# A change to a kernel

A Trainium2 kernel in Tile. Each change is traced through the code before it is run; then its result is given, and at the end why.

## The inputs

From the reference program:

~~~python
D_MODEL = 1024
BATCH = 1
SEQ = 256
DEPTH = 2
CHUNK = 64
N_A_LAYERS = DEPTH // 2
N_B_LAYERS = DEPTH - N_A_LAYERS
RWKV_HEAD = 64
RWKV_HEADS = D_MODEL // RWKV_HEAD
DECAY_LORA = 64
A_LORA = 64
GATE_LORA = 160
LNX_EPS = 64e-5
DA_HEAD_DIM = 64
DA_HEADS = D_MODEL // (2 * DA_HEAD_DIM)
DA_V_DIM = 2 * DA_HEAD_DIM
ROPE_DIM = DA_HEAD_DIM // 4
ROPE_THETA = 500000.0
Q_BLOCK = 128
SUBLN_EPS = 1e-5
D_FF = ((8 * D_MODEL + 3 * 256 - 1) // (3 * 256)) * 256
NORM_EPS = 1e-6
DEPTH_2 = 1
GRID_W = 64
CTX_LEN = 256
HG_DIM = 128
HG_WIDTH = D_MODEL // 2
HG_HEADS = HG_WIDTH // HG_DIM
MLP_WIDTH = D_MODEL - HG_WIDTH
MLP_HEADS = 4
MLP_DIM = MLP_WIDTH // MLP_HEADS
MLP_CHUNK = 128
SCAN_CHUNK = 32
MIX_WIDTH = HG_WIDTH + MLP_WIDTH
PROJ_WIDTH = 5 * HG_WIDTH + 2 * MLP_WIDTH
D_FF_2 = 2816
CONV_W = 3
EPS = 1e-6
_drawn_inputs = setup_inputs
def setup_inputs(seed=0):
    out = dict(first_inputs(seed))
    for name, value in second_inputs(seed + 1).items():
        if name != "x":
            out[name + "_2"] = value
    return out
def setup_inputs(seed=0):
    import zlib
    import numpy as np
    out = dict(_drawn_inputs(seed))
    spreads = {}
    factors = {'rw_w1': 3.411,
     'rw_w2': 3.428,
     'rw_lnx_w': 4.044,
     'kv_g': 3.62,
     'k_norm_g': 5.536,
     'da_q_norm_g': 5.339,
     'da_lam_q2': 3.422,
     'da_subln_g': 5.789,
     'ctx_2': 8.0,
     'c_ctx_2': 8.0,
     'b_ada_2': 3.47,
     'norm_mix_2': 2.689,
     'norm_ffn_2': 2.844,
     'hg_norm_2': 6.037,
     'sgu_norm_g_2': 4.995,
     'sgu_norm_b_2': 8.0,
     'b_spatial_2': 5.621,
     'conv_b_2': 8.0}
    for name, (base, spread) in spreads.items():
        noise = np.random.default_rng([zlib.crc32(name.encode()), seed]).standard_normal(out[name].shape)
        drawn = base * np.exp(spread * noise) if base else spread * noise
        out[name] = __import__('jax').numpy.asarray(drawn.astype(out[name].dtype))
    for name, factor in factors.items():
        out[name] = (out[name] * factor).astype(out[name].dtype)
    return out
~~~

## The kernel

This version passes the check below. Parts that the changes do not touch are left out, as marked.

~~~python
import math
from contextlib import ExitStack
import numpy as np
import concourse.bass as bass
import concourse.tile as tile
from concourse import mybir
F32 = mybir.dt.float32
F32R = mybir.dt.float32r
I32 = mybir.dt.int32
AF = mybir.ActivationFunctionType
ALU = mybir.AluOpType
AX = mybir.AxisListType.X
P = 128
T = 256
D = 1024
NF = 22
EPS = 1e-6
LNX_EPS = 64e-5
SUBLN_EPS = 1e-5
DECAY_C = math.exp(-0.5)
LAM_INIT = 0.8 - 0.6 * math.exp(-0.3 * 1)
def _cols(v):
    return np.ascontiguousarray(v.reshape(-1, P).T)
class _Pack:
    def __init__(self):
        self.parts, self.at, self.n = [], {}, 0
    def add(self, name, a):
        a = np.asarray(a, np.float32).reshape(P, -1)
        self.at[name] = (self.n, a.shape[1])
        self.parts.append(a)
        self.n += a.shape[1]
def _const_pack():
# ... lines 33 to 42 left out
    half = 8
    inv = np.power(500000.0, -np.arange(0, 16, 2, dtype=np.float32) / 16).astype(np.float32)
    ang = (np.arange(T, dtype=np.float32)[:, None] * inv[None]).astype(np.float32)
    cos, sin = np.cos(ang).reshape(2, P, half), np.sin(ang).reshape(2, P, half)
    k.add("rcos", np.concatenate([cos, cos], 2).transpose(1, 0, 2))
    k.add("rsin", np.concatenate([-sin, sin], 2).transpose(1, 0, 2))
    return k
def _level_pack():
    k = _Pack()
    p, c = np.arange(P)[:, None], np.arange(P)[None, :]
    s, t = p % 32, np.arange(32)[None, :]
    for m in (8, 4, 2, 1):
        k.add(f"lev{m}", (s // (2 * m) == t // (2 * m)) & (s // m != t // m))
    k.add("in16", s // 16 == t // 16)
    tri = [p > c, p < c, np.ones((P, P), bool)]
    return np.concatenate(tri, 1), np.concatenate(k.parts, 1), k.at
def _fm_chunks(w):
    d, f = w.shape
    return np.ascontiguousarray(w.reshape(d // P, P, f // P, P).transpose(2, 1, 0, 3)).reshape(f // P, P, -1)
def _tm_chunks(w):
    d, f = w.shape
    return np.ascontiguousarray(
        w.reshape(d // 256, 2, P, f // 512, 512).transpose(3, 0, 2, 1, 4)).reshape(-1, P, 1024)
def _gu_chunks(w):
    d, f2 = w.shape
    return np.ascontiguousarray(
        w.reshape(d // P, P, 2, f2 // 256, P).transpose(3, 2, 1, 0, 4)).reshape(-1, P, 1024)
def _down_chunks(w):
    return w.reshape(-1, P, w.shape[1])
def _layout(i):
    g = lambda n: np.asarray(i[n], np.float32)
    o = {}
    k = _const_pack()
# ... lines 76 to 81 left out
    for fb in range(8):
# ... lines 83 to 106 left out
    o["w_ak"], o["w_av"] = _tm_chunks(kv[:, :D]), _tm_chunks(kv[:, D:])
    o["w_aq"], o["w_ao"] = _tm_chunks(g("da_w_q")[0]), _tm_chunks(g("da_w_o")[0])
    o["arow"] = np.concatenate([g("k_norm_g")[:16], g("da_q_norm_g")[0, :16], g("da_lam_q1")[0], g("da_lam_q2")[0],
                                g("da_lam_k1")[0], g("da_lam_k2")[0]])[None]
# ... lines 111 to 125 left out
    for n, v in (("kn_g", g("k_norm_g")), ("qn_g", g("da_q_norm_g")[0])):
        k2.add(n, np.tile(np.concatenate([np.ones(16, np.float32), v[16:]]), 2))
# ... lines 128 to 131 left out
    k2.add("bsp", g("b_spatial_2")[0].T)
    k2.add("taps", g("conv_w_2")[0].reshape(9, NF, P).transpose(2, 1, 0))
    k2.add("convb", _cols(g("conv_b_2")[0]))
    o["cst2"] = np.concatenate(k2.parts, 1)
# ... lines 136 to 138 left out
NRAW = 5
NHI = 3
def body(ctx, tc, a, at, dbg=None):
    nc = tc.nc
    V, S, G, PE = nc.vector, nc.scalar, nc.gpsimd, nc.tensor
    uid = [0]
    def nm(s):
        uid[0] += 1
        return f"{s}_{uid[0]}"
    class Pool:
        def __init__(self, name, side="left", psum=False):
            kind = dict(space=bass.MemoryType.PSUM) if psum else dict(side=side)
            self.cm = tc.tile_pool(name=name, bufs=1, reuse_waits="tile", **kind)
            self.p = self.cm.__enter__()
        def __call__(self, tag, n=1024, bufs=1, dt=F32):
            return self.p.tile([P, n], dt, tag=tag, name=nm(tag), bufs=bufs)
        def close(self):
            self.cm.__exit__(None, None, None)
# ... lines 157 to 161 left out
    def bank(tag, pool=pt, bufs=2):
        return pool(tag, 512, bufs)
    scr = [sx]
    def scratch(tag, n, bufs):
        return scr[0](tag, n, bufs)
    def small(s, n):
        return scratch("s32", 32, 12)[:, :n]
    def dump(name, *aps):
        if dbg is not None and name in dbg:
            w = dbg[name].shape[1] // len(aps)
            for i, ap in enumerate(aps):
                nc.sync.dma_start(dbg[name][:, i * w:(i + 1) * w], ap)
    class FMt:
        def __init__(self, pool, tag, dt=F32):
            self.t = [pool(tag, 1024, 2, dt) for _ in range(2)]
            self.v = [t_.rearrange("p (k c) -> p k c", k=4) for t_ in self.t]
        def k(self, i):
            return self.v[i // 4][:, i % 4]
        def sl(self, b, t):
            return self.v[b][:, :, t * P:(t + 1) * P]
    def pairHL(pool, tag):
        return FMt(pool, tag + "h", F32R), FMt(pool, tag + "l", F32R)
    def bc(ap, shape):
        return ap.to_broadcast(shape)
    def hs(ap, d):
        return ap.rearrange("p (h d) -> p h d", d=d)
    def tmt(pool, tag):
        return [pool(tag, 1024, 2) for _ in range(2)]
    cst = cp("cst", a["cst"].shape[1])
    xres = [cp(f"xres{t}") for t in range(2)]
    for t in range(2):
        nc.sync.dma_start(xres[t], a["x"][:, t])
    nc.scalar.dma_start(cst, a["cst"])
    def C(n):
        o, w = at[n]
        return cst[:, o:o + w]
    ident = C("ident")
    mhalf = cp("mhalf", 32)
    G.memset(mhalf, -0.5)
    def fetch(dram, i):
        raw = wp("raw", 1024, NRAW)
        nc.sync.dma_start(raw, dram[i])
        return raw
    def wside(name, n=1024, rows=P):
        t_ = wp("raw", 1024, NRAW)
        nc.scalar.dma_start(t_[:rows, :n], a[name])
        return t_[:, :n]
    def sub(eng, out, raw, hi):
        (eng or V).tensor_tensor(out=out, in0=raw, in1=hi.bitcast(F32), op=ALU.subtract)
    def split(raw, hi, lo, eng=None):
        S.copy(hi, raw)
        sub(eng, lo, raw, hi)
    def stream(dram, i, k, eng=None):
        raw = fetch(dram, i)
        hi, lo = wp("hi", 1024, NHI, F32R), wp("lo", 1024, NHI, F32R)
        split(raw, hi, lo, eng)
        return [w.rearrange("p (k c) -> p k c", k=k) for w in (hi, lo)]
    def mm(out, l, r, start=True, stop=True):
        PE.matmul(out, lhsT=l, rhs=r, start=start, stop=stop, skip_group_check=True)
    def mm3(out, lh, ll, rh, rl, start, stop):
        mm(out, lh, rh, start, False)
        mm(out, lh, rl, False, False)
        mm(out, ll, rh, False, stop)
    def tr4(src, tag="tr", by=None):
        ps = bank(tag)
        for j in range(4):
            o, s_ = ps[:, j * P:(j + 1) * P], src[:, j * P:(j + 1) * P]
            if by is None:
                PE.transpose(o, s_, ident)
            else:
                mm(o, s_, by)
        return ps
    def power(ms, n):
        r = small("rstd", n)
        G.tensor_tensor(out=r, in0=ms, in1=mhalf[:, :n], op=ALU.pow)
        return r
    def rstd(ss, n, scale, eps):
        ms = small("ms", n)
        V.tensor_scalar(out=ms, in0=ss, scalar1=scale, scalar2=eps, op0=ALU.mult, op1=ALU.add)
        return power(ms, n)
    RD = math.sqrt(D)
    def row_rstd(src):
        sq, ss, ms = scratch("sq", 512, 2), small("ss", 2), small("ms", 1)
        for n in range(2):
            S.activation(sq, src[:, n * 512:(n + 1) * 512], AF.Square, accum_out=ss[:, n:n + 1])
        V.scalar_tensor_tensor(out=ms, in0=ss[:, 0:1], scalar=EPS * D, in1=ss[:, 1:2], op0=ALU.add, op1=ALU.add)
        return power(ms, 1)
    def normT(src, t, *evacs, tag="tr"):
        r = row_rstd(src)
        dg = scratch("dg", P, 2)
        V.tensor_scalar(out=dg, in0=ident, scalar1=r, scalar2=RD, op0=ALU.mult, op1=ALU.mult)
        for b in range(2):
            ps = hs(tr4(src[:, b * 512:(b + 1) * 512], tag, dg), P)
            for ev in evacs:
                ev(t, b, ps)
    def gain_ev(hid, gain, shift=None):
        def ev(t, b, ps):
            hi, lo = hid[0].sl(b, t), hid[1].sl(b, t)
            if shift is not None:
                rw = hs(scratch("gr", 512, 2), P)
                V.tensor_tensor(out=rw, in0=ps, in1=bc(gain[:, 4 * b:4 * b + 4].unsqueeze(2), [P, 4, P]), op=ALU.mult)
                V.tensor_tensor(out=rw, in0=rw, in1=bc(shift[:, 4 * b:4 * b + 4].unsqueeze(2), [P, 4, P]), op=ALU.add)
                split(rw, hi, lo)
                return
            for j in range(4):
                g_ = gain[:, 4 * b + j:4 * b + j + 1]
                S.activation(hi[:, j], ps[:, j], AF.Copy, scale=g_)
                V.scalar_tensor_tensor(out=lo[:, j], in0=ps[:, j], scalar=g_, in1=hi[:, j].bitcast(F32),
                                       op0=ALU.mult, op1=ALU.subtract)
        return ev
    def tmT(src, t, hid, scale=None):
        for b in range(2):
            pj = hs(tr4(src[:, b * 512:(b + 1) * 512]), P)
            hi, lo = hid[0].sl(b, t), hid[1].sl(b, t)
            if scale is None:
                split(pj, hi, lo)
            else:
                S.activation(hi, pj, AF.Copy, scale=scale)
                V.scalar_tensor_tensor(out=lo, in0=pj, scalar=scale, in1=hi.bitcast(F32),
                                       op0=ALU.mult, op1=ALU.subtract)
    def ptm(jobs, hid, lag=2, eng=lambda m: None, acc_bank=lambda: bank("p")):
        xh, xl = hid
        steps = [(j, g) for j in range(len(jobs)) for g in range(4)]
        loaded, acc = {}, {}
        for i in range(len(steps) + lag):
            for t in range(2):
                m = i - lag * t
                if not 0 <= m < len(steps):
                    continue
                j, g = steps[m]
                w, c0, fin = jobs[j]
                if m not in loaded:
                    loaded[m] = stream(w, c0 + g, 2, eng(m))
                wh, wl = loaded[m]
                if g == 0:
                    acc[j, t] = acc_bank()
                for k in range(2):
                    kk = 2 * g + k
                    tk = slice(t * P, (t + 1) * P)
                    mm3(acc[j, t], xh.k(kk)[:, tk], xl.k(kk)[:, tk], wh[:, k], wl[:, k], kk == 0, kk == 7)
                if g == 3:
                    fin(t, acc[j, t])
    def pfm(w, i, hid, eng=lambda f: None):
        xh, xl = hid
        ps = bank("p")
        for f in range(2):
            wh, wl = stream(w, 2 * i + f, 8, eng(f))
            for k in range(8):
                mm3(ps[:, f * T:(f + 1) * T], wh[:, k], wl[:, k], xh.k(k), xl.k(k), k == 0, k == 7)
        return ps
    def add_res(n):
        def fin(t, ps):
            sl = xres[t][:, n * 512:(n + 1) * 512]
            V.tensor_tensor(out=sl, in0=sl, in1=ps, op=ALU.add)
        return fin
    H = [slice(0, 64), slice(64, 128)]
    F = [slice(0, T), slice(T, 2 * T)]
    SP, LP, EP = Pool("solve", "right"), Pool("loop", "right"), Pool("early", "right")
# ... lines 320 to 326 left out
    def ev_h(t, b, ps):
        V.tensor_tensor(out=h.sl(b, t), in0=ps, in1=bc(gm0[:, 4 * b:4 * b + 4].unsqueeze(2), [P, 4, P]), op=ALU.mult)
    for t in range(2):
        normT(xres[t], t, ev_h)
    for b in range(2):
        hv, dv = h.v[b], hh.v[b]
        V.tensor_scalar(out=dv[:, :, 0:1], in0=hv[:, :, 0:1], scalar1=-1.0, scalar2=None, op0=ALU.mult)
        V.tensor_tensor(out=dv[:, :, 1:T], in0=hv[:, :, 0:T - 1], in1=hv[:, :, 1:T], op=ALU.subtract)
    def mix(j, dst, eng=V):
        mu = C(f"mu{j}")
        for b in range(2):
            d_ = dst.v[b] if isinstance(dst, FMt) else hs(EP("mixr", 1024, 2), T)
            if eng is G:
                G.tensor_tensor(out=d_, in0=hh.v[b], in1=bc(mu[:, 4 * b:4 * b + 4].unsqueeze(2), [P, 4, T]), op=ALU.mult)
                G.tensor_tensor(out=d_, in0=d_, in1=h.v[b], op=ALU.add)
            else:
                for k in range(4):
                    kk = 4 * b + k
# ... lines 345 to 357 left out
    ps = bank("p")
# ... lines 359 to 366 left out
    ps = bank("p")
# ... lines 368 to 374 left out
    AP_, XP = Pool("state"), Pool("chain", "right")
# ... lines 376 to 378 left out
    V.tensor_scalar(out=omka, in0=ka, scalar1=-1.0, scalar2=1.0, op0=ALU.mult, op1=ALU.add)
    PR, MK, BT, MA, RB = [], [], [], [], []
# ... lines 381 to 387 left out
    Tin = tI.rearrange("p (t f c) -> p f c t", t=32, c=4)
    c4 = lambda t_: t_.rearrange("p (f c s) -> p f c s", f=2, s=64)
    for fp in range(4):
        f2 = slice(2 * fp, 2 * fp + 2)
        col = lambda v, f: v[:, 2 * fp + f:2 * fp + f + 1]
        tl = lambda: XP("t2", 512, 12)
        ps = pfm(a["w_k"], fp, xk)
        kps, rps = tl(), rT[fp]
# ... lines 396 to 409 left out
        G.tensor_tensor(out=sg, in0=cs, in1=sg, op=ALU.subtract)
        e1, e3, e2, kp, rk = tl(), tl(), tl(), tl(), tl()
        S.activation(e1, cs, AF.Exp, scale=-DECAY_C)
        S.activation(e3, cs, AF.Exp, scale=DECAY_C)
        S.activation(e2, sg, AF.Exp, scale=-DECAY_C)
# ... lines 415 to 418 left out
        V.tensor_tensor(out=kp, in0=kps, in1=kp, op=ALU.mult)
        G.tensor_tensor(out=al, in0=al, in1=e3, op=ALU.mult)
        G.tensor_tensor(out=rk, in0=rps, in1=kp, op=ALU.mult)
        prt = AP_("PR", 1024, 4).rearrange("p (f c j s) -> p f c j s", f=2, c=4, j=2)
        bkt = XP("BK").rearrange("p (f c j s) -> p f c j s", f=2, c=4, j=2)
        V.tensor_tensor(out=prt[:, :, :, 1, :], in0=c4(rps), in1=c4(e1), op=ALU.mult)
# ... lines 425 to 427 left out
        for hp in range(2):
            V.tensor_tensor(out=bkt[H[hp], :, :, 1 - hp, :], in0=c4(kp)[H[hp]], in1=c4(e3)[H[hp]], op=ALU.mult)
            for f in range(2):
                V.scalar_tensor_tensor(out=bkt[H[hp], f, :, hp, :], in0=c4(kps)[H[hp], f], scalar=col(kk_[H[hp]], f),
                                       in1=c4(al)[H[hp], f], op0=ALU.mult, op1=ALU.mult)
        ssps = bank("tr")
        for f in range(2):
            for t in range(2):
# ... lines 436 to 440 left out
        V.tensor_scalar(out=n2, in0=ssps[:, 0:8], scalar1=1e-24, scalar2=-1.0, op0=ALU.max, op1=ALU.mult)
# ... lines 442 to 450 left out
        for f in range(2):
            for jx in range(2):
                ps = bank("G1", xps)
                for c in range(4):
                    for hp in range(2):
                        o = hp if jx == 0 else 1 - hp
                        mm(ps[H[o], c * P:(c + 1) * P], bkt[H[hp], f, c, o],
                           prt[H[hp], f, c].rearrange("p j s -> p (j s)"))
                p4 = hs(ps, P)
                if jx:
                    V.tensor_tensor(out=mk[:, f], in0=p4, in1=m4, op=ALU.mult)
                else:
                    V.tensor_tensor(out=ma[:, f], in0=p4[:, :, 0:64], in1=m4[:, :, 0:64], op=ALU.mult)
                    V.tensor_tensor(out=rb[:, f], in0=p4[:, :, 64:], in1=m4[:, :, 64:], op=ALU.mult)
# ... lines 465 to 469 left out
        G.tensor_tensor(out=hs(bw, P), in0=bkt.rearrange("p f c j s -> p (f c) (j s)"),
                        in1=bc(wc[:, f2].rearrange("p f c -> p (f c)").unsqueeze(2), [P, 8, P]), op=ALU.mult)
# ... lines 472 to 488 left out
        V.tensor_tensor(out=tmp[:, s + 1:, 0:s], in0=bc(Ab[:, s + 1:, s:s + 1], shp),
                        in1=bc(Tb[:, s:s + 1, 0:s], shp), op=ALU.mult)
        V.tensor_tensor(out=Tb[:, s + 1:, 0:s], in0=Tb[:, s + 1:, 0:s], in1=tmp[:, s + 1:, 0:s], op=ALU.add)
    TT = [hs(VP("TT", 1024, 2), 64) for _ in range(2)]
    blk = lambda ap: ap.rearrange("p (f h v) -> p f h v", f=8, h=2)
    pair = lambda ap: ap.rearrange("p h v -> p (h v)")
    uvs = [blk(VP("uv", 1024, 4)) for _ in range(4)]
    for z in TT:
# ... lines 497 to 519 left out
    for i in range(4):
        ps = bank("tr")
        for f in range(2):
            fb = 2 * i + f
# ... lines 524 to 527 left out
        ps = bank("p")
# ... lines 529 to 535 left out
        V.tensor_tensor(out=bsl, in0=bsl, in1=hs(ps, T), op=ALU.mult)
# ... lines 537 to 539 left out
    V.tensor_tensor(out=T0, in0=T0, in1=bc(nsb.rearrange("p f c -> p (f c)").unsqueeze(1), [P, 32, 32]), op=ALU.mult)
    for qd in (1, 3, 0, 2):
        i, r = qd % 2, slice(32 * qd, 32 * qd + 32)
        for b in range(2):
            S.copy(TT[b][r, :, 32 * i:32 * i + 32], TX[r, :, 16 * b:16 * b + 16].rearrange("p t b -> p b t"))
    for st in range(2):
        ps2 = [bank("mg", tps) for _ in range(2)]
        for b in range(32):
            o = slice((b % 16) * 32, (b % 16) * 32 + 32)
            for hp in range(2):
                bh = hp * 64
                if st == 0:
                    mm(ps2[b // 16][bh + 32:bh + 64, o], MA[b // 8][bh:bh + 32, (b // 4) % 2, b % 4, 32:64],
                       T0[bh:bh + 32, :, b])
                else:
                    mm(ps2[b // 16][bh:bh + 32, o], V1[bh + 32:bh + 64, b], TT[b // 16][bh + 32:bh + 64, b % 16, 32:64])
        for b in range(2):
            ps = hs(ps2[b], 32)
            for hp in range(2):
                bh = hp * 64
                cpy = S.copy if hp else V.tensor_copy
                if st == 0:
                    cpy(V1[bh + 32:bh + 64, 16 * b:16 * b + 16], ps[bh + 32:bh + 64])
                else:
                    cpy(TT[b][bh:bh + 32, :, 32:64], ps[bh:bh + 32])
    tps.close()
    SP.close()
    YP, ZP, wps = Pool("yg", "right"), Pool("zt", "right"), Pool("wps", psum=True)
    Y = tmt(VP, "bvY")
# ... lines 569 to 571 left out
    S_, W_, U_ = (blk(z) for z in zt)
    Sw = hs(ZP("Sw", 512), 64)
    for c in range(4):
# ... lines 575 to 577 left out
        for fb in range(8):
            g, fl = fb // 4, fb % 4
            mm(pair(wv_[g][:, fl]), MK[fb // 2][:, fb % 2, c], pair(uv[:, fb]), fl == 0, False)
        for g in range(2):
# ... lines 582 to 596 left out
            if c < 3:
                Sp = bank("tr")
                spv = hs(Sp[:, :256], 64)
                for fl in range(4):
                    fb = 4 * g + fl
                    for hp in range(2):
                        mm(spv[H[hp], fl], BT[fb // 2][:, fb % 2, c, 64 * hp:64 * hp + 64], uv[:, fb, hp])
                for hp in range(2):
                    if c:
                        V.tensor_tensor(out=S_[H[hp], gs, hp], in0=spv[H[hp]], in1=Sw[H[hp], gs], op=ALU.add)
                    else:
                        V.tensor_copy(S_[H[hp], gs, hp], spv[H[hp]])
                    if c < 2:
                        G.tensor_tensor(out=Sw[H[hp], gs], in0=S_[H[hp], gs, hp],
                                        in1=bc(wc[H[hp], gs, c + 1:c + 2], [64, 4, 64]), op=ALU.mult)
            for hp in range(2):
                S.copy(U_[H[hp], gs, hp], uv[H[hp], gs, hp])
            for fl in range(4):
                fb = 4 * g + fl
                mm(pair(wv_[g][64:128, fl]), RB[fb // 2][:, fb % 2, c], pair(U_[:, fb]), False, True)
            S.copy(Y[t][K_, g * 512:(g + 1) * 512], W2[g][64:128])
    dump("Y", *Y)
    yg = pairHL(YP, "yg")
    for t in range(2):
        yt = Y[t]
        y64 = hs(yt, 64)
        mu, var = small("mu", 16), small("var", 16)
        V.tensor_reduce(out=mu, in_=y64, axis=AX, op=ALU.add)
        V.tensor_scalar(out=mu, in0=mu, scalar1=1.0 / 64, scalar2=None, op0=ALU.mult)
        V.tensor_tensor(out=y64, in0=y64, in1=bc(mu.unsqueeze(2), [P, 16, 64]), op=ALU.subtract)
        for b in range(2):
            sq = scratch("sq", 512, 2)
            S.activation(sq, yt[:, b * 512:(b + 1) * 512], AF.Square)
            V.tensor_reduce(out=var[:, 8 * b:8 * b + 8], in_=hs(sq, 64), axis=AX, op=ALU.add)
        rs = rstd(var, 16, 1.0 / 64, LNX_EPS)
        V.tensor_tensor(out=y64, in0=y64, in1=bc(rs.unsqueeze(2), [P, 16, 64]), op=ALU.mult)
        for b in range(2):
            pj, rw = hs(tr4(yt[:, b * 512:(b + 1) * 512]), P), hs(scratch("gr", 512, 2), P)
            V.tensor_tensor(out=rw, in0=pj, in1=gl.sl(b, t), op=ALU.mult)
            V.tensor_tensor(out=rw, in0=rw, in1=b1.sl(b, t), op=ALU.add)
            split(rw, yg[0].sl(b, t), yg[1].sl(b, t))
    wps.close()
    ZP.close()
    VP.close()
    AP_.close()
    ptm([(a["w_o"], 4 * n, add_res(n)) for n in range(2)], yg)
    YP.close()
    dump("x1", *xres)
    def ffn(gu, dn, gain, shift, hook, fin, extra=None, eng=lambda f: None):
        fp_, fps = Pool("ffn"), Pool("fps", psum=True)
        hh_, hl_ = hid = pairHL(fp_, "fh")
        for t in range(2):
            normT(xres[t], t, gain_ev(hid, gain, shift))
        acc = [bank("acc", fps, 4) for _ in range(4)]
        def down(fb, t, w, ah, al_):
            ts = slice(t * P, (t + 1) * P)
            for n in range(2):
                mm3(acc[2 * t + n], ah[:, ts], al_[:, ts], w[0][:, n], w[1][:, n], fb == 0, fb == NF - 1)
        pend = []
        for fb in range(NF):
            ps = bank("p")
            for f in range(2):
                wh, wl = stream(gu, 2 * fb + f, 8, eng(f))
                for k in range(8):
                    mm3(ps[:, f * T:(f + 1) * T], wh[:, k], wl[:, k], hh_.k(k), hl_.k(k), k == 0, k == 7)
            raw = fp_("act", T, 2)
            hook(fp_, fb, ps, raw)
            ah, al_ = fp_("acth", T, 3, F32R), fp_("actl", T, 3, F32R)
            split(raw, ah, al_)
            pend.append((fb, ah, al_))
            if fb and fb < NF - 1:
                f0, ah, al_ = pend.pop(0)
                w = stream(dn, f0, 2)
                for t in range(2):
                    down(f0, t, w, ah, al_)
            if extra:
                extra(fb)
        ws = [stream(dn, p_[0], 2) for p_ in pend]
        for t in range(2):
            for w, (f0, ah, al_) in zip(ws, pend):
                down(f0, t, w, ah, al_)
        for t in range(2):
            for n in range(2):
                fin(n)(t, acc[2 * t + n])
        fps.close()
        fp_.close()
    def silu_hook(fp_, fb, ps, raw):
        sl = fp_("silu", T, 2)
        S.activation(sl, ps[:, :T], AF.Silu)
        V.tensor_tensor(out=raw, in0=sl, in1=ps[:, T:], op=ALU.mult)
    ada, adc = cp("ada", 48), cp("adc", 16)
    gm = cp("gm", 24).rearrange("p (a k) -> p a k", a=3)
    HP, DP = Pool("hst"), Pool("ada")
    hst = HP("hst")
    crow, junk = tmt(DP, "crow"), DP("junk")
    for i in range(2):
        nc.scalar.dma_start(crow[i], a["crow"][:, i * D:(i + 1) * D].to_broadcast([P, D]))
        S.activation(crow[i], crow[i], AF.Silu)
    def ada_extra(lo, hi):
        def extra(fb):
            for e in range(lo + (hi - lo) * fb // NF, lo + (hi - lo) * (fb + 1) // NF):
                raw = fetch(a["w_ada"], e)
                for src, dst in ((crow[0], ada), (crow[1], adc)):
                    if dst is ada or e < 16:
                        V.tensor_tensor_reduce(out=junk, in0=raw, in1=src, scale=1.0, scalar=0.0, op0=ALU.mult,
                                               op1=ALU.add, accum_out=dst[:, e:e + 1])
        return extra
    ffn(a["gu0"], a["dn0"], C("g_ffn0"), None, silu_hook, add_res, ada_extra(0, 20))
    dump("x2", *xres)
    tc.keep_in_program_order(S.preload_act_table_set("natural_log_exp_and_others"))
    bad = C("b_ada")
    V.tensor_tensor(out=adc, in0=adc, in1=bad[:, :16], op=ALU.add)
    V.scalar_tensor_tensor(out=gm[:, 2], in0=adc[:, 8:16], scalar=1.0, in1=C("n_mix"), op0=ALU.add, op1=ALU.mult)
    AT, AQ, aps = Pool("att"), Pool("attq", "right"), Pool("aps", psum=True)
    pj = lambda: bank("pj", aps, 4)
    kvh, qh = pairHL(AQ, "kvh"), pairHL(AQ, "qh")
    for t in range(2):
        normT(xres[t], t, gain_ev(kvh, C("kv_g")), gain_ev(qh, C("g_mix1")))
    arow = AT("arow", 288)
    nc.scalar.dma_start(arow, a["arow"].to_broadcast([P, 288]))
    lp, ls = AT("lp", 128), small("ls", 2)
    V.tensor_tensor(out=lp, in0=arow[:, 32:160], in1=arow[:, 160:288], op=ALU.mult)
    V.tensor_reduce(out=ls, in_=hs(lp, 64), axis=AX, op=ALU.add)
    S.activation(ls, ls, AF.Exp)
    nlam, subg = cp("nlam", 1), cp("subg", 1)
    V.scalar_tensor_tensor(out=nlam, in0=ls[:, 1:2], scalar=-LAM_INIT, in1=ls[:, 0:1], op0=ALU.add, op1=ALU.subtract)
    V.tensor_scalar(out=subg, in0=C("subln"), scalar1=1.0 - LAM_INIT, scalar2=None, op0=ALU.mult)
    rcos, rsin = C("rcos").rearrange("p (t d) -> p t d", t=2), C("rsin").rearrange("p (t d) -> p t d", t=2)
    def qk_job(w, out, goff, gname):
        rot = AT("rot", 64, 2).rearrange("p (a t d) -> p a t d", a=2, t=2)
        gr = arow[:, goff:goff + 16]
        V.tensor_tensor(out=rot[:, 0], in0=rcos, in1=bc(gr.unsqueeze(1), [P, 2, 16]), op=ALU.mult)
        for i in range(2):
            V.tensor_tensor(out=rot[:, 1, :, 8 * i:8 * i + 8], in0=rsin[:, :, 8 * i:8 * i + 8],
                            in1=bc(gr[:, 8 - 8 * i:16 - 8 * i].unsqueeze(1), [P, 2, 8]), op=ALU.mult)
        def fin_n(n):
            def fin(t, ps):
                sq, ss = scratch("sq", 512, 2), small("qss", 8)
                S.activation(sq, ps, AF.Square)
                V.tensor_reduce(out=ss, in_=hs(sq, 64), axis=AX, op=ALU.add)
                r = rstd(ss, 8, 1.0 / 64, EPS)
                xs = AT("qx", 512, 2)
                x3, sw = hs(xs, 64), hs(AT("rsw", 128, 2), 16)
                V.tensor_tensor(out=x3, in0=hs(ps, 64), in1=bc(r.unsqueeze(2), [P, 8, 64]), op=ALU.mult)
                for i in range(2):
                    V.tensor_tensor(out=sw[:, :, 8 * i:8 * i + 8], in0=x3[:, :, 8 - 8 * i:16 - 8 * i],
                                    in1=bc(rot[:, 1, t:t + 1, 8 * i:8 * i + 8], [P, 8, 8]), op=ALU.mult)
                V.tensor_tensor(out=x3[:, :, 0:16], in0=x3[:, :, 0:16], in1=bc(rot[:, 0, t:t + 1], [P, 8, 16]),
                                op=ALU.mult)
                V.tensor_tensor(out=x3[:, :, 0:16], in0=x3[:, :, 0:16], in1=sw, op=ALU.add)
                S.activation(out.sl(n, t), hs(tr4(xs), P), AF.Copy, scale=C(gname))
            return fin
        return [(w, 4 * n, fin_n(n)) for n in range(2)]
    kT, qT, av = FMt(AT, "kT"), FMt(AT, "qT"), tmt(AT, "av")
    ptm(qk_job(a["w_ak"], kT, 0, "kn_g"), kvh, acc_bank=pj)
    ptm(qk_job(a["w_aq"], qT, 16, "qn_g"), qh, acc_bank=pj)
    ptm([(a["w_av"], 4 * n, (lambda n: lambda t, ps: S.copy(av[t][:, n * 512:(n + 1) * 512], ps))(n))
         for n in range(2)], kvh, acc_bank=pj)
    AQ.close()
    aps.close()
    AO, cps = Pool("atto", "right"), Pool("cps", psum=True)
    oT = pairHL(AO, "oT")
    for i, h0, nh in [(0, 0, 4), (0, 4, 4)] + [(1, 2 * g, 2) for g in range(4)]:
        nk = P * (i + 1)
        scp = [bank("sc", cps, 3), bank("sc", cps, 3)]
        mx, se, inv, cf = small("mx", 8), small("se", 8), small("inv", 8), small("cf", 4)
        pe = [AT("pe", 512, 4) for _ in range(2)]
        for j in range(2):
            for u in range(nh):
                mm(scp[j][:, u * nk:(u + 1) * nk], qT.k(h0 + u)[H[j], i * P:(i + 1) * P], kT.k(h0 + u)[H[j], :nk])
            V.memset(hs(scp[j], nk)[0:64, :, nk - 64:nk], -1e30)
            V.tensor_reduce(out=mx[:, j * nh:(j + 1) * nh], in_=hs(scp[j], nk), axis=AX, op=ALU.max)
        V.tensor_scalar(out=mx[:, :2 * nh], in0=mx[:, :2 * nh], scalar1=-0.125, scalar2=None, op0=ALU.mult)
        for j in range(2):
            for u in range(nh):
                m = j * nh + u
                S.activation(pe[j][:, u * nk:(u + 1) * nk], scp[j][:, u * nk:(u + 1) * nk], AF.Exp,
                             bias=mx[:, m:m + 1], scale=0.125, accum_out=se[:, m:m + 1])
        V.reciprocal(inv[:, :2 * nh], se[:, :2 * nh])
        V.scalar_tensor_tensor(out=cf[:, :nh], in0=inv[:, nh:2 * nh], scalar=nlam, in1=se[:, :nh],
                               op0=ALU.mult, op1=ALU.mult)
        for u in range(nh):
            us = slice(u * nk, (u + 1) * nk)
            V.scalar_tensor_tensor(out=pe[0][:, us], in0=pe[1][:, us], scalar=cf[:, u:u + 1],
                                   in1=pe[0][:, us], op0=ALU.mult, op1=ALU.add)
        pT = AT("pT", 512, 2)
        S.copy(pT, tr4(pe[0]))
        po = bank("po", cps, 1)
        for u in range(nh):
            for b in range(i + 1):
                mm(po[:, u * P:(u + 1) * P], pT[:, u * nk + b * P:u * nk + (b + 1) * P],
                   av[b][:, (h0 + u) * P:(h0 + u + 1) * P], b == 0, b == i)
        sq, ss, f_ = scratch("sq", 512, 2), small("oss", 4), small("of", 4)
        for u in range(nh):
            S.activation(sq[:, u * P:(u + 1) * P], po[:, u * P:(u + 1) * P], AF.Square, scale=inv[:, u:u + 1],
                         accum_out=ss[:, u:u + 1])
        r = rstd(ss[:, :nh], nh, 1.0 / P, SUBLN_EPS)
        V.tensor_tensor(out=f_[:, :nh], in0=r, in1=inv[:, :nh], op=ALU.mult)
        og = AT("og", 512, 2)
        V.tensor_tensor(out=hs(og, P)[:, :nh], in0=hs(po, P)[:, :nh], in1=bc(f_[:, :nh].unsqueeze(2), [P, nh, P]),
                        op=ALU.mult)
        pt_ = bank("tr")
        for u in range(nh):
            PE.transpose(pt_[:, u * P:(u + 1) * P], og[:, u * P:(u + 1) * P], ident)
        hi, lo = (o.v[h0 // 4][:, h0 % 4:h0 % 4 + nh, i * P:(i + 1) * P] for o in oT)
        S.activation(hi, hs(pt_, P)[:, :nh], AF.Copy, scale=subg)
        V.scalar_tensor_tensor(out=lo, in0=hs(pt_, P)[:, :nh], scalar=subg, in1=hi.bitcast(F32),
                               op0=ALU.mult, op1=ALU.subtract)
    def logsig(pool, ps, g_, k_):
        t_ = pool("ls", 512, 2)
        S.activation(t_, ps, AF.Abs)
        S.activation(t_, t_, AF.Exp, scale=-1.0)
        S.activation(t_, t_, AF.Ln, bias=1.0)
        V.scalar_tensor_tensor(out=g_, in0=ps, scalar=0.0, in1=t_, op0=ALU.min, op1=ALU.subtract)
        V.tensor_tensor(out=t_, in0=g_, in1=ps, op=ALU.subtract)
        S.activation(k_, t_, AF.Exp)
    CX = Pool("ctx", "right")
    scr[0] = CX
    ch, cv = pairHL(CX, "ch"), CX("cv")
    ev = gain_ev(ch, gm[:, 2], adc[:, 0:8])
    for t in range(2):
        cx = CX("cx", 1024, 1)
        nc.scalar.dma_start(cx, a["ctx"][:, t * D:(t + 1) * D])
        normT(cx, t, ev, tag="p")
    ptm([(a["w_iv"], 0, lambda t, ps: S.copy(cv[:, t * 512:(t + 1) * 512], ps))], ch, 0, lambda m: G)
    tri_c = CX("tri", 384)
    nc.scalar.dma_start(tri_c, a["tri"])
    def ctx_dir(dr, w):
        cg, ck = CX("cg"), CX("ck")
        def fin(t, ps):
            ts = slice(t * 512, (t + 1) * 512)
            logsig(CX, ps, cg[:, ts], ck[:, ts])
        ptm([(w, 0, fin)], ch, 0, lambda m: G)
        far = 1 - dr
        for t in range(2):
            ts = slice(t * 512, (t + 1) * 512)
            ps = bank("p")
            mm(ps, tri_c[:, dr * P:(dr + 1) * P], cg[:, ts], True, t == far)
            if t != far:
                mm(ps, tri_c[:, 2 * P:], cg[:, far * 512:(far + 1) * 512], False, True)
            ex_ = CX("ls", 512, 2)
            S.activation(ex_, ps, AF.Exp)
            V.tensor_tensor(out=ck[:, ts], in0=ck[:, ts], in1=ex_, op=ALU.mult)
        ps = bank("p")
        for hd in range(4):
            hs_ = slice(hd * P, (hd + 1) * P)
            for t in range(2):
                ts = slice(t * 512 + hd * P, t * 512 + (hd + 1) * P)
                mm(ps[:, hs_], ck[:, ts], cv[:, ts], t == 0, t == 1)
        S.copy(hst[:, dr * 512:(dr + 1) * 512], ps)
    ctx_dir(0, a["w_cf"])
    scr[0] = sx
    ptm([(a["w_ao"], 4 * n, add_res(n)) for n in range(2)], oT, acc_bank=lambda: bank("sc", cps, 3))
    dump("x3", *xres)
    ctx_dir(1, a["w_cb"])
    dump("hst", hst)
    CX.close()
    AO.close()
    cps.close()
    AT.close()
    ffn(a["gu1"], a["dn1"], C("g_ffn1"), None, silu_hook, add_res, ada_extra(20, 48))
    DP.close()
    dump("x4", *xres)
    GP = Pool("grow")
    MX, MH, mps = Pool("mix"), Pool("mh", "right"), Pool("mps", psum=True)
    V.tensor_tensor(out=ada, in0=ada, in1=bad, op=ALU.add)
    for j, (o, n_) in enumerate(((8, "n_mix"), (32, "n_ffn"))):
        V.scalar_tensor_tensor(out=gm[:, j], in0=ada[:, o:o + 8], scalar=1.0, in1=C(n_), op0=ALU.add, op1=ALU.mult)
    mh = pairHL(MH, "mh")
    for t in range(2):
        normT(xres[t], t, gain_ev(mh, gm[:, 0], ada[:, 0:8]))
    tc.keep_in_program_order(S.preload_act_table_set("natural_log_exp_and_others"))
    gf, kf, gb, kb, qc, ef, eb = (MX(n) for n in ("gf", "kf", "gb", "kb", "qc", "ef", "eb"))
    G.memset(ef, 0.0)
    G.memset(eb, 0.0)
    for w, g_, k_ in ((a["w_ff"], gf, kf), (a["w_fb"], gb, kb)):
        for i in range(2):
            s_ = slice(i * 512, (i + 1) * 512)
            logsig(MX, pfm(w, i, mh), g_[:, s_], k_[:, s_])
    for i in range(2):
        s_ = slice(i * 512, (i + 1) * 512)
        S.activation(qc[:, s_], pfm(a["w_q"], i, mh), AF.Silu)
    V.tensor_scalar(out=qc, in0=qc, scalar1=128.0 ** -0.5, scalar2=None, op0=ALU.mult)
    lv = lambda ap, m: ap.rearrange("p (b h s) -> p b h s", h=2, s=m)
    ht = lambda ap: hs(ap, P)
    def k_exp(ke, m):
        kl = lv(ke, m)
        S.activation(kl[:, :, 0], lv(ef, m)[:, :, 0], AF.Exp)
        S.activation(kl[:, :, 1], lv(eb, m)[:, :, 1], AF.Exp)
        G.tensor_tensor(out=kl[:, :, 0], in0=kl[:, :, 0], in1=lv(kf, m)[:, :, 0], op=ALU.mult)
        G.tensor_tensor(out=kl[:, :, 1], in0=kl[:, :, 1], in1=lv(kb, m)[:, :, 1], op=ALU.mult)
    def level(m):
        ke, qe = MX("ke", 1024, 2), MX("qe", 1024, 2)
        kl, ql = lv(ke, m), lv(qe, m)
        if m == 1:
            G.tensor_copy(kl[:, :, 0], lv(kf, m)[:, :, 0])
            G.tensor_copy(kl[:, :, 1], lv(kb, m)[:, :, 1])
        else:
            k_exp(ke, m)
        S.activation(ql[:, :, 1], lv(gf, m)[:, :, 1], AF.Exp)
        S.activation(ql[:, :, 0], lv(gb, m)[:, :, 0], AF.Exp)
        V.tensor_tensor(out=qe, in0=qe, in1=qc, op=ALU.mult)
        return ht(ke), ht(qe)
    def widen(m):
        f_, b_, lf, lb = lv(gf, m), lv(gb, m), lv(ef, m), lv(eb, m)
        sh = [P, 1024 // (2 * m), m]
        V.tensor_tensor(out=lf[:, :, 0], in0=lf[:, :, 0], in1=bc(f_[:, :, 1, m - 1:m], sh), op=ALU.add)
        V.tensor_tensor(out=lb[:, :, 1], in0=lb[:, :, 1], in1=bc(b_[:, :, 0, 0:1], sh), op=ALU.add)
        V.tensor_tensor(out=f_[:, :, 1], in0=f_[:, :, 1], in1=bc(f_[:, :, 0, m - 1:m], sh), op=ALU.add)
        V.tensor_tensor(out=b_[:, :, 0], in0=b_[:, :, 0], in1=bc(b_[:, :, 1, 0:1], sh), op=ALU.add)
# ... lines 907 to 910 left out
    LV = lambda n: levs[:, lat_[n][0]:lat_[n][0] + 32].bitcast(I32)
    Pc = hs(MX("Pc", 256), 32)
    for m in (0, 1, 2, 4, 8):
        if m:
            Kl, Ql = level(m)
        else:
            ke = MX("ke", 1024, 2)
            G.tensor_tensor(out=ke, in0=kf, in1=kb, op=ALU.add)
            Kl, Ql = ht(ke), ht(qc)
        ps = bank("tr")
        for x in range(8):
            for i in range(4):
# ... lines 923 to 925 left out
        if m:
            V.copy_predicated(Pc, bc(LV(f"lev{m}").unsqueeze(1), [P, 8, 32]), psv)
            widen(m)
        else:
            S.copy(Pc, psv)
    pl = [bank("pl", mps), bank("pl", mps)]
    for m in (16, 32, 64):
        Kl, Ql = level(m)
        for x in range(8):
            ps, o = pl[x // 4], (x % 4) * P
            w_ = max(m, 32)
            for i in range(P // w_):
                si = slice(w_ * i, w_ * i + w_)
                j = i if m == 16 else i ^ 1
                mm(ps[si, o + w_ * j:o + w_ * j + w_], Kl[:, x, si], Ql[:, x, w_ * j:w_ * j + w_])
        widen(m)
# ... lines 942 to 947 left out
    tot = small("tot", 8)
    for dr, (src, edge) in enumerate(((gf, P - 1), (gb, P))):
        S.activation(tot[:, 4 * dr:4 * dr + 4], hs(src, T)[:, :, edge], AF.Exp)
        S.activation(QD[dr], src, AF.Exp)
        V.tensor_tensor(out=QD[dr], in0=QD[dr], in1=qc, op=ALU.mult)
        ds_ = slice(dr * 512, (dr + 1) * 512)
        V.tensor_tensor(out=hs(hsc[:, ds_], P), in0=hs(hst[:, ds_], P),
                        in1=bc(tot[:, 4 * dr:4 * dr + 4].unsqueeze(2), [P, 4, P]), op=ALU.mult)
# ... lines 956 to 959 left out
    PX = MX("PX").rearrange("p (d h s) -> p d h s", d=2, h=4)
    for dr in range(2):
        ps = bank("px", mps)
# ... lines 963 to 965 left out
    mv, ga, uu, vm = (MX(n) for n in ("mv", "ga", "uu", "vm"))
    cols = lambda x, t: x[:, t * 512:(t + 1) * 512]
    ptm([(a["w_iv"], 0, lambda t, ps: S.copy(cols(mv, t), ps)),
         (a["w_vm"], 0, lambda t, ps: S.activation(cols(vm, t), ps, AF.Gelu)),
         (a["w_u"], 0, lambda t, ps: S.activation(cols(uu, t), ps, AF.Gelu)),
         (a["w_ga"], 0, lambda t, ps: S.activation(cols(ga, t), ps, AF.Silu))], mh)
    brow = MX("brow", 2048)
    nc.scalar.dma_start(brow[:, :1536], a["brow"].to_broadcast([P, 1536]))
# ... lines 974 to 977 left out
    grow = tmt(GP, "grow")
    for i, o in enumerate((16, 40)):
        for b in range(2):
            ps = bank("px", mps)
# ... lines 982 to 993 left out
        V.tensor_reduce(out=mu, in_=v3, axis=AX, op=ALU.add)
        V.tensor_scalar(out=mu, in0=mu, scalar1=1.0 / P, scalar2=None, op0=ALU.mult)
        V.tensor_tensor(out=v3, in0=v3, in1=bc(mu.unsqueeze(2), [P, 4, P]), op=ALU.subtract)
        S.activation(sq, vmt, AF.Square)
        V.tensor_reduce(out=var, in_=hs(sq, P), axis=AX, op=ALU.add)
        r = rstd(var, 4, 1.0 / P, EPS)
        V.tensor_tensor(out=v3, in0=v3, in1=bc(r.unsqueeze(2), [P, 4, P]), op=ALU.mult)
        V.tensor_tensor(out=vmt, in0=vmt, in1=sgg, op=ALU.mult)
        V.tensor_tensor(out=vmt, in0=vmt, in1=sgb, op=ALU.add)
        ps = bank("px", mps)
# ... lines 1004 to 1009 left out
        G.tensor_tensor(out=cols(ga, t), in0=cols(ga, t), in1=hgb, op=ALU.mult)
    MH.close()
    MT = Pool("mT", "right")
    mT = pairHL(MT, "mT")
    for t in range(2):
        ps = bank("px", mps)
        for hd in range(4):
            h_ = slice(hd * P, (hd + 1) * P)
            hb = slice(512 + hd * P, 512 + (hd + 1) * P)
            mm(ps[:, h_], Psb[:, 2 * hd + t], cols(mv, t)[:, h_], True, False)
            mm(ps[:, h_], PX[:, 1 - t, hd], cols(mv, 1 - t)[:, h_], False, False)
            mm(ps[:, h_], QDv[0][:, 2 * hd + t], (hst if t == 0 else hsc)[:, h_], False, False)
            mm(ps[:, h_], QDv[1][:, 2 * hd + t], (hst if t == 1 else hsc)[:, hb], False, True)
        sq, ss = scratch("sq", 512, 2), small("oss", 4)
        S.activation(sq, ps, AF.Square)
        V.tensor_reduce(out=ss, in_=hs(sq, P), axis=AX, op=ALU.add)
        r = rstd(ss, 4, 1.0 / P, EPS)
        V.tensor_tensor(out=hs(mo[t][:, :512], P), in0=hs(ps, P), in1=bc(r.unsqueeze(2), [P, 4, P]), op=ALU.mult)
        V.tensor_tensor(out=mo[t][:, :512], in0=mo[t][:, :512], in1=cols(ga, t), op=ALU.mult)
        tmT(mo[t], t, mT)
    dump("mo", *mo)
    def gated_res(i, n):
        def fin(t, ps):
            ns = slice(n * 512, (n + 1) * 512)
            tm_ = scratch("gr", 512, 2)
            V.tensor_tensor(out=tm_, in0=ps, in1=grow[i][:, ns], op=ALU.mult)
            V.tensor_tensor(out=xres[t][:, ns], in0=xres[t][:, ns], in1=tm_, op=ALU.add)
        return fin
    ptm([(a["w_out"], 4 * n, gated_res(0, n)) for n in range(2)], mT)
    mps.close()
    MT.close()
    MX.close()
    dump("x5", *xres)
    taps = C("taps").rearrange("p (f k) -> p f k", k=9)
    convb = C("convb")
    def conv_hook(fp_, fb, ps, raw):
        gs, acc = fp_("gs", T, 2), fp_("cacc", T, 2)
        S.copy(gs, ps[:, T:])
        g4, a4 = hs(gs, 64), hs(acc, 64)
        S.activation(acc, gs, AF.Identity, scale=taps[:, fb, 4:5], bias=convb[:, fb:fb + 1])
        for dy, dx in ((1, 0), (1, 2), (0, 1), (0, 0), (0, 2), (2, 0), (2, 1), (2, 2)):
            ro = slice(max(0, 1 - dy), 4 - max(0, dy - 1))
            co = slice(max(0, 1 - dx), 64 - max(0, dx - 1))
            ri = slice(ro.start + dy - 1, ro.stop + dy - 1)
            ci = slice(co.start + dx - 1, co.stop + dx - 1)
            k = 3 * dy + dx
            V.scalar_tensor_tensor(out=a4[:, ro, co], in0=g4[:, ri, ci], scalar=taps[:, fb, k:k + 1],
                                   in1=a4[:, ro, co], op0=ALU.mult, op1=ALU.add)
        S.activation(acc, acc, AF.Gelu)
        V.tensor_tensor(out=raw, in0=acc, in1=ps[:, :T], op=ALU.mult)
    ffn(a["gu2"], a["dn2"], gm[:, 1], ada[:, 24:32], conv_hook, lambda n: gated_res(1, n), None,
        lambda f: G if f else V)
    OP = Pool("out")
    frow = OP("frow")
    nc.scalar.dma_start(frow, a["frow"].to_broadcast([P, D]))
    G.tensor_scalar(out=frow, in0=frow, scalar1=RD, scalar2=None, op0=ALU.mult)
    for t in range(2):
        r = row_rstd(xres[t])
        o = OP("o", 1024, 2)
        V.scalar_tensor_tensor(out=o, in0=xres[t], scalar=r, in1=frow, op0=ALU.mult, op1=ALU.mult)
        nc.sync.dma_start(a["out"][t * P:(t + 1) * P], o)
    OP.close()
    GP.close()
    HP.close()
def kernel(**inputs):
    import concourse.bacc as bacc
    from concourse.bass_utils import run_bass_kernel_spmd
    arrays, at = _layout(inputs)
    nc = bacc.Bacc("TRN2", target_bir_lowering=False, num_devices=1)
    ap = {n: nc.dram_tensor("in_" + n, v.shape, F32, kind="ExternalInput").ap() for n, v in arrays.items()}
    ap["out"] = nc.dram_tensor("out_0", (T, D), F32, kind="ExternalOutput").ap()
    with tile.TileContext(nc, schedule_with_timeline_sim=True) as tc:
        with ExitStack() as ctx:
            body(ctx, tc, ap, at)
    r = run_bass_kernel_spmd(nc, [{"in_" + n: v for n, v in arrays.items()}], core_ids=[0])
    return r.results[0]["out_0"].reshape(1, T, D)
~~~

## The check

Each version is built for the chip and then run in the instruction-level simulator with its race detector on. The run must end, and the outputs must be finite and agree with the reference within bounds. A version can fail by a data race, a semaphore race, a deadlock, NaN or inf, wrong values, a read of memory that it has not written, or a refusal by the build. The simulator fills memory that was never written with NaN and refuses most reads of bytes that still belong to an earlier tile. Tile gives a tile its slot at its first write; tiles of one tag take their slots in the order in which the code first writes them, while other ready work may be reordered; a deadlock over slots is found when the kernel is built.

## Change 1, to the kernel above

~~~diff
--- before.py
+++ after.py
@@ -233,7 +233,7 @@
         return ps
     def power(ms, n):
         r = small("rstd", n)
-        G.tensor_tensor(out=r, in0=ms, in1=mhalf[:, :n], op=ALU.pow)
+        G.tensor_scalar(out=r, in0=ms, scalar1=0.0, scalar2=-0.5, op0=ALU.add, op1=ALU.pow)
         return r
     def rstd(ss, n, scale, eps):
         ms = small("ms", n)
@@ -642,7 +642,7 @@
     ptm([(a["w_o"], 4 * n, add_res(n)) for n in range(2)], yg)
     YP.close()
     dump("x1", *xres)
-    def ffn(gu, dn, gain, shift, hook, fin, extra=None, eng=lambda f: None):
+    def ffn(gu, dn, gain, shift, hook, fin, extra=None, eng=lambda f: None, lag=1):
         fp_, fps = Pool("ffn"), Pool("fps", psum=True)
         hh_, hl_ = hid = pairHL(fp_, "fh")
         for t in range(2):
@@ -654,17 +654,17 @@
                 mm3(acc[2 * t + n], ah[:, ts], al_[:, ts], w[0][:, n], w[1][:, n], fb == 0, fb == NF - 1)
         pend = []
         for fb in range(NF):
-            ps = bank("p")
+            ps = bank("p" if fb % 4 < 2 else "tr")
             for f in range(2):
                 wh, wl = stream(gu, 2 * fb + f, 8, eng(f))
                 for k in range(8):
                     mm3(ps[:, f * T:(f + 1) * T], wh[:, k], wl[:, k], hh_.k(k), hl_.k(k), k == 0, k == 7)
             raw = fp_("act", T, 2)
             hook(fp_, fb, ps, raw)
-            ah, al_ = fp_("acth", T, 3, F32R), fp_("actl", T, 3, F32R)
+            ah, al_ = fp_("acth", T, 4, F32R), fp_("actl", T, 4, F32R)
             split(raw, ah, al_)
             pend.append((fb, ah, al_))
-            if fb and fb < NF - 1:
+            if lag <= fb < NF - 1:
                 f0, ah, al_ = pend.pop(0)
                 w = stream(dn, f0, 2)
                 for t in range(2):
@@ -703,7 +703,6 @@
         return extra
     ffn(a["gu0"], a["dn0"], C("g_ffn0"), None, silu_hook, add_res, ada_extra(0, 20))
     dump("x2", *xres)
-    tc.keep_in_program_order(S.preload_act_table_set("natural_log_exp_and_others"))
     bad = C("b_ada")
     V.tensor_tensor(out=adc, in0=adc, in1=bad[:, :16], op=ALU.add)
     V.scalar_tensor_tensor(out=gm[:, 2], in0=adc[:, 8:16], scalar=1.0, in1=C("n_mix"), op0=ALU.add, op1=ALU.mult)
@@ -753,6 +752,7 @@
     ptm([(a["w_av"], 4 * n, (lambda n: lambda t, ps: S.copy(av[t][:, n * 512:(n + 1) * 512], ps))(n))
          for n in range(2)], kvh, acc_bank=pj)
     AQ.close()
+    tc.keep_in_program_order(S.preload_act_table_set("natural_log_exp_and_others"))
     aps.close()
     AO, cps = Pool("atto", "right"), Pool("cps", psum=True)
     oT = pairHL(AO, "oT")
@@ -1058,7 +1058,7 @@
         S.activation(acc, acc, AF.Gelu)
         V.tensor_tensor(out=raw, in0=acc, in1=ps[:, :T], op=ALU.mult)
     ffn(a["gu2"], a["dn2"], gm[:, 1], ada[:, 24:32], conv_hook, lambda n: gated_res(1, n), None,
-        lambda f: G if f else V)
+        lambda f: G if f else V, 2)
     OP = Pool("out")
     frow = OP("frow")
     nc.scalar.dma_start(frow, a["frow"].to_broadcast([P, D]))
~~~

### Trace

1. The diff, hunk by hunk.
- `power`: GpSimd `tensor_tensor` with `op=ALU.pow` against `mhalf` becomes GpSimd `tensor_scalar` with immediates 0.0 and -0.5, `op0=ALU.add, op1=ALU.pow`. It touches tag "s32"; `mhalf` loses its reader.
- `ffn` gains `lag=1`.
- The gate/up PSUM tile alternates between tags "p" and "tr" (pool `pt`, 2 slots each); "acth" and "actl" go from 3 to 4 slots; the pop condition becomes `lag <= fb < NF - 1`.
- The first activation-table preload is removed after the first `ffn`.
- It is re-inserted after `AQ.close()`.
- The third `ffn` gets `lag=2`, which touches tags "hi", "lo" (NHI = 3) and "raw" (NRAW = 5).

2. `power`. Are the operands legal and written? `ms` and `r` come from `small`, fp32 in `scratch("s32", 32, 12)`, an SBUF tile, so no PSUM operand reaches GpSimd. VectorE writes `ms` in `rstd` or `row_rstd` before the call. The value (ms + 0)^-0.5 equals the old one, with ms > 0 through the eps term. The opcode is new, though: pow moves from a two-tensor instruction to the second scalar stage. The Trainium skill does not say whether GpSimd accepts that form. This stays open as a possible refusal by the build.

3. Pops with lag = 1. `1 <= fb < 21` is the same set as `fb and fb < NF - 1`, so calls one and two keep their sequence: fb = 1 pops 0, fb = 20 pops 19, and `pend` ends as [20, 21].

4. Pops with lag = 2. fb = 0 and 1 pop nothing; fb = 2 pops 0; fb = 10 pops 8; fb = 20 pops 18; fb = 21 pops nothing. `pend` ends as [19, 20, 21]. Each bank of `acc` sees f0 = 0 first (`fb == 0` starts) and f0 = 21 last (`fb == NF - 1` stops), all 22 blocks once.

5. "acth"/"actl" slots. At `split(raw, ah, al_)` for fb = 3, tiles 1, 2 and 3 are pending and tile 0 had its readers issued in trip 2. At the tail 19, 20, 21 are live. Three live tiles fit in 4 slots. Growth is 1 KiB per tag, 2 KiB per partition, too small to sum.

6. "hi"/"lo" in the tail. `ws = [stream(dn, p_[0], 2) for p_ in pend]` now makes three tiles per tag. Each is read for t = 0 and again for t = 1, so in the order written all three are live together: 3 of NHI = 3 slots. Does any earlier tile need a `ws` tile before it frees? The three earlier tiles are the down weights of f0 = 18 and the gate/up weights 42 and 43. Their readers are `down(18, ...)` and the `mm3` calls of fb = 21, which read no `ws` tile and precede the tail in the code. The fit is exact and no cycle forms. Each "raw" tile is freed by its own `split`, and `extra` is None in this call.

7. PSUM tags. fb = 0, 1 take "p"; 2, 3 take "tr"; 4, 5 "p"; 10, 11 "tr"; 20, 21 "p". Both come from `bank` with 512 columns and 2 slots, so no bank is added: 4 in `pt` tags plus 4 for "acc". Is a "tr" tile still held? The `normT` tiles are consumed by `gain_ev` into `hid`, which every gate/up matmul of this call reads. Each `ps` is released by `hook`, which needs only `ps`, "gs", "cacc", "silu", "act" and the constants `taps` and `convb`. The slot wait for fb = 4 is hook 0, which depends on no later matmul.

8. Written-bits in `ps`. The f = 0 group starts at `k == 0` and ends before the f = 1 group starts. The Trainium skill, "PSUM — Partial Sum Buffer", states that a starting matmul clears bits over the bank but not data, and that matmuls start and complete in program order. Columns 0..255 therefore keep their finished sum, whichever tag's bank is used. Both halves are fully overwritten before the hook reads them.

9. The preload. Between the old and new place ScalarE runs Square, Copy and `S.activation(ls, ls, AF.Exp)`. The Trainium skill, "ScalarE: Activation LUTs", warns that a function missing from the active set gives wrong values silently, and states that a back-end pass places a load before each activation needing one. The kernel's Silu and Gelu calls have no explicit preload in the printed lines, consistent with that pass. The preload touches no tile, so no data wait leaves with it. Its new neighbours are the `av` copies and the softmax Exp.

10. The definitions of `pt`, `wp`, `sx` and `cp` (lines 157 to 161) are left out, as are parts of `_const_pack`, `_layout` and `mix`.

11. Weighing. No fault is certain in the printed lines. The tightest new access is the three `ws` tiles in the tail, closed by `NHI = 3` and step 6. The open risk is the GpSimd `tensor_scalar` with pow, which would be met first, at the build. Since the printed lines show no rule broken, the forecast is a pass, with a refusal of that instruction the likeliest alternative.

Verdict before the run: it passes the check (chance of passing: 57 in 100).

### Result

The version was refused by the build.

~~~text
AssertionError: tensor_scalar on nc.gpsimd: op0=add and op1=pow must each be one of bypass, add, subtract, mult, max, min, is_equal, is_gt, is_ge, is_le, is_lt, the Pool engine's TENSOR_SCALAR op set (neuron-cc: NCC_IXCG966 "Instruction engine check failed (Pool)"; a bit-vector op pair is a Vector-engine-only form there, NCC_IBIR766). not_equal and the bit-vector ops run on nc.vector.tensor_scalar; divide, pow, mod and abs_max on neither engine's tensor_scalar
  line 330, in body: normT(xres[t], t, ev_h)
  line 250, in normT: r = row_rstd(src)
  line 248, in row_rstd: return power(ms, 1)
[cut]
~~~

## Trying a fix

Step 2 left this open as a possible refusal by the build, and step 11 ranked it likeliest: the message rejects op1=pow in `tensor_scalar` on GpSimd, reached through `row_rstd` at line 248, and on VectorE too. The repair needs the two-tensor pow against `mhalf`, which is still written.

~~~diff
--- before.py
+++ after.py
@@ -234,5 +234,5 @@
     def power(ms, n):
         r = small("rstd", n)
-        G.tensor_scalar(out=r, in0=ms, scalar1=0.0, scalar2=-0.5, op0=ALU.add, op1=ALU.pow)
+        G.tensor_tensor(out=r, in0=ms, in1=mhalf[:, :n], op=ALU.pow)
         return r
     def rstd(ss, n, scale, eps):
~~~

The restored `tensor_tensor` form built and ran in the passing kernel, and `mhalf` is still filled by `G.memset`, so this refusal goes. The build stopped at the first `normT`, so the rest of the change is untested: four slots for "acth" and "actl", 2 KiB more per partition, alternating "p" and "tr", three live `ws` tiles in three slots, and the moved preload. Slot order and SBUF space are the main remaining risks. Chance of passing: 80 in 100.

The patched version passed the check.

The run confirms that the refusal came from the new `tensor_scalar` line and that the remaining hunks pass together; none was tested alone, and the patched version was not run on a chip. Step 11 had not ranked the refusal first, as the try's opening suggests: it forecast a pass and called the refusal the likeliest alternative. The patch cures the fault: the refused instruction is gone and the value stays. It gives up the `power` hunk, so `mhalf` keeps its reader. The printed code shows no better place to mend, since `power` is where the pow is issued.

## Why change 1 failed

The deciding rule comes from the build's message: both ops of a GpSimd `tensor_scalar` must belong to the Pool engine's set for that instruction. The `add` stage qualifies and the pow stage does not, so an equal value does not make the new form legal.

Before the change, the exponent came in as a tensor operand. The quoted set is that of `tensor_scalar` and does not govern `tensor_tensor`, the form that the build accepted.

On a chip. The build refuses this version, so no program exists and nothing reaches a chip.

The trace in hindsight. Step 2 reached the faulty line and left it unresolved: "This stays open as a possible refusal by the build." Step 11 went wrong by weighing that open item towards a pass: "Since the printed lines show no rule broken, the forecast is a pass". The absence of a stated rule was taken as support for an instruction form that the kernel had not used.

The printed code pointed the other way. The passing kernel kept a tile, `mhalf`, filled with -0.5 and read in the printed lines only to feed pow as a tensor operand, a detour that hints that an immediate may not work. No printed `tensor_scalar` call of that kernel uses pow; they use mult, add and max.

The counts of steps 3 to 7 hold on recount: tails [20, 21] and [19, 20, 21], three `ws` tiles in `NHI = 3` slots, 2 KiB of growth. The patched version keeps those `ffn` lines and the moved preload, and it passed, so the refusal hid no second fault that the check finds.

To carry over. When a change moves an ALU op to another instruction form or another engine, such as pow from `tensor_tensor` to `tensor_scalar` on GpSimd, check the op set of the new form on that engine. A constant tile kept only to serve as the operand is a sign that the immediate form may not be allowed.
